# A change to a kernel

A Trainium2 kernel in Tile. Each change is traced through the code before it is run; then its result is given, and at the end why.

## The inputs

From the reference program:

~~~python
D_MODEL = 1024
BATCH = 1
SEQ = 512
DEPTH = 2
GRID_W = 64
CTX_LEN = 256
ROPE_BASE = 10000.0
LN_EPS = 1e-6
RMS_EPS = 1e-6
RET_HEADS = 4
RET_HEAD_DIM = 128
RET_WIDTH = RET_HEADS * RET_HEAD_DIM
RET_CHUNK = 128
MLA_HEADS = 4
MLA_Q_RANK = 384
MLA_KV_RANK = 256
MLA_NOPE = 128
MLA_ROPE = 64
MLA_V = 128
MLA_WIDTH = MLA_HEADS * MLA_V
ATTN_BLOCK = 128
LRU_WIDTH = 512
LRU_BLOCKS = 8
LRU_BLOCK = LRU_WIDTH // LRU_BLOCKS
LRU_C = 8.0
LRU_CONV = 4
SSD_HEADS = 8
SSD_HEAD_DIM = 64
SSD_WIDTH = SSD_HEADS * SSD_HEAD_DIM
SSD_GROUPS = 2
SSD_STATE = 128
SSD_CONV = 4
SSD_CHUNK = 128
SSD_XBC = SSD_WIDTH + 2 * SSD_GROUPS * SSD_STATE
N_BRANCH = 4
BRANCH_WIDTH = 512
D_FF = 2816
FFN_CONV = 3
DEEPNORM_ALPHA = (2 * DEPTH) ** 0.25
DEEPNORM_BETA = (8 * DEPTH) ** -0.25
IN_SPLITS = (N_BRANCH * D_MODEL, RET_WIDTH, RET_WIDTH, RET_WIDTH, RET_WIDTH, MLA_Q_RANK, MLA_KV_RANK, MLA_ROPE, LRU_WIDTH, LRU_WIDTH, SSD_WIDTH, SSD_XBC, 2 * SSD_HEADS)
IN_WIDTH = sum(IN_SPLITS)
~~~

The reference program's inputs, by name, type and shape:

~~~text
x: float32 [1, 512, 1024]
c: float32 [1, 1024]
ctx: float32 [1, 256, 1024]
c_ctx: float32 [1024]
ada_w: float32 [2, 1024, 6144]
ada_b: float32 [2, 6144]
w_in: float32 [2, 1024, 9424]
ret_decay: float32 [2, 2, 4]
ret_gn_w: float32 [2, 512]
ret_gn_b: float32 [2, 512]
mla_q_norm: float32 [2, 384]
mla_w_uq: float32 [2, 384, 768]
mla_kv_norm: float32 [2, 256]
mla_w_ukv: float32 [2, 256, 1024]
lru_conv_w: float32 [2, 4, 512]
lru_conv_b: float32 [2, 512]
lru_gate_w: float32 [2, 2, 2, 8, 64, 64]
lru_gate_b: float32 [2, 2, 2, 512]
lru_lambda: float32 [2, 2, 512]
ssd_conv_w: float32 [2, 4, 1024]
ssd_conv_b: float32 [2, 1024]
ssd_dt_bias: float32 [2, 2, 8]
ssd_a_log: float32 [2, 2, 8]
ssd_d: float32 [2, 8]
ssd_norm_w: float32 [2, 512]
w_branch: float32 [2, 4, 512, 1024]
w_out: float32 [2, 1024, 1024]
ln1_w: float32 [2, 1024]
ln1_b: float32 [2, 1024]
ffn_w_up: float32 [2, 1024, 5632]
ffn_conv_w: float32 [2, 3, 5632]
ffn_conv_b: float32 [2, 5632]
ffn_w_down: float32 [2, 2816, 1024]
ln2_w: float32 [2, 1024]
ln2_b: float32 [2, 1024]
~~~

## The kernel

This version passes the check below. Parts that the changes do not touch are left out, as marked.

~~~python
import numpy as np
import concourse.bass as bass
import concourse.tile as tile
from concourse import mybir
F32 = mybir.dt.float32
F32R = mybir.dt.float32r
AF = mybir.ActivationFunctionType
ALU = mybir.AluOpType
AX = mybir.AxisListType
PSUM = bass.MemoryType.PSUM
DRAM = bass.MemoryType.DRAM
P = 128
D = 1024
DEPTH = 2
SEQ = 512
CTX = 256
T = CTX + SEQ
NT = T // P
D_FF = 2816
NF = D_FF // P
LN_EPS = 1e-6
RMS_EPS = 1e-6
ALPHA = (2 * DEPTH) ** 0.25
RET_SCALE = 128 ** -0.5
MLA_SCALE = 192 ** -0.5
GELU_C = (2.0 / np.pi) ** 0.5
SEG_C = (0, CTX)
SEG_L = (CTX, SEQ)
N_SLOT = 32
N_SLOT_FF = 22
N_HALF = 14
_CO = {}
_n = 0
for _name, _w in (("ident", 128), ("cosr", 256), ("sinr", 256), ("cosm", 128), ("sinm", 128), ("posf", 128), ("posb", 128), ("mu", 128), ("ml", 128), ("rowf", 128), ("rowb", 128), ("col", 2), ("sel", 2)):
    _CO[_name] = (_n, _w)
    _n += _w
NCONST = _n
_PO = {}
# ... lines 39 to 42 left out
NPV = _n
NPR = 48
TCOPT = dict(schedule_with_timeline_sim=False)
def MARK(nc, name):
    pass
def trunk(tc, xin, cc, const, pv, pr, rows, ada_b, ada_w, w_in, w_uq, w_ukv, w_lg, w_br, w_out, w_up, w_dn, out):
    nc = tc.nc
    uid = [0]
    def nm(p):
        uid[0] += 1
        return f"{p}{uid[0]}"
    from contextlib import ExitStack
    with ExitStack() as ctx:
        E = ctx.enter_context
        cp = E(tc.tile_pool(name="cp", bufs=1))
        lp = E(tc.tile_pool(name="lp", bufs=1))
        sm = E(tc.tile_pool(name="sm", bufs=4))
        tp = E(tc.tile_pool(name="tp", bufs=4))
        wp = E(tc.tile_pool(name="wp", bufs=3))
        hp = E(tc.tile_pool(name="hp", bufs=16))
        cur = []
        dp = E(tc.tile_pool(name="dp", bufs=1, space=DRAM))
        pg = E(tc.tile_pool(name="pg", bufs=4, space=PSUM))
        pc = E(tc.tile_pool(name="pc", bufs=4, space=PSUM))
        act, dve, pool, pe, sy = nc.scalar, nc.vector, nc.gpsimd, nc.tensor, nc.sync
        def S(dt=F32, w=T):
            return cur[-1].tile([P, w], dt, tag="q" if w == 512 and len(cur) == 2 else "s", name=nm("s"), **({"bufs": N_HALF} if w == 512 and len(cur) == 2 else {}))
        def G():
            return pg.tile([P, 512], F32, tag="g", name=nm("g"))
        def C():
            return pc.tile([P, 512], F32, tag="c", name=nm("c"))
        def small(n, tag="sm", dt=F32):
            return sm.tile([P, n], dt, tag=tag, name=nm(tag))
        def T256(dt=F32, tag="t"):
            return tp.tile([P, 256], dt, tag=tag, name=nm("t"), bufs=3 if tag == "t" else 4)
        def tt(o, a, b, op):
            dve.tensor_tensor(out=o, in0=a, in1=b, op=op)
        def ts(o, a, s1, op0, s2=None, op1=None):
            if s2 is None:
                dve.tensor_scalar(out=o, in0=a, scalar1=s1, scalar2=None, op0=op0)
            else:
                dve.tensor_scalar(out=o, in0=a, scalar1=s1, scalar2=s2, op0=op0, op1=op1)
        def stt(o, a, s, b, op0, op1):
            dve.scalar_tensor_tensor(out=o, in0=a, scalar=s, in1=b, op0=op0, op1=op1)
        MUL, ADD, SUB, MAX, MIN = ALU.mult, ALU.add, ALU.subtract, ALU.max, ALU.min
        cst = cp.tile([P, NCONST], F32, name="cst")
        sy.dma_start(out=cst, in_=const)
        def K(name):
            o, w = _CO[name]
            return cst[:, o:o + w]
# ... lines 93 to 97 left out
        identr = cp.tile([16, 16], F32R, name="identr")
        act.copy(identr, ident[0:16, 0:16])
        nhalf = cp.tile([P, 16], F32, name="nhalf")
        dve.memset(nhalf, -0.5)
        def rpow(o, a):
            pool.tensor_tensor(out=o, in0=a, in1=nhalf[:, 0:a.shape[-1]], op=ALU.pow)
        def unit(ap, f=1024, shape=None):
            with tc.high_priority(offset=300):
                raw = wp.tile([P, 1024], F32, tag="wr", name=nm("wr"))
                sy.dma_start(out=raw[:, 0:f], in_=ap[:, 0:f])
                hi = wp.tile([P, 1024], F32R, tag="wh", name=nm("wh"))
                act.copy(hi[:, 0:f], raw[:, 0:f])
                lo = wp.tile([P, 1024], F32R, tag="wl", name=nm("wl"))
                tt(lo[:, 0:f], raw[:, 0:f], hi[:, 0:f].bitcast(F32), SUB)
            if shape is None:
                return hi, lo
            a, b = shape
            return (hi[:, 0:f].rearrange("p (a b) -> p a b", a=a), lo[:, 0:f].rearrange("p (a b) -> p a b", a=a))
        def split(src, hi, lo):
            act.copy(hi, src)
            tt(lo, src, hi.bitcast(F32), SUB)
        def mm3(o, sh, sl, mh, ml, start, stop):
            pe.matmul(o, lhsT=sh, rhs=mh, start=start, stop=False)
            pe.matmul(o, lhsT=sh, rhs=ml, start=False, stop=False)
            pe.matmul(o, lhsT=sl, rhs=mh, start=False, stop=stop)
        def fm(wh, wl, nk, x, segs):
            res = []
            for off, n in segs:
                ps = G()
                for k in range(nk):
                    xh, xl = x[k]
                    mm3(ps[:, 0:n], wh[:, k, :], wl[:, k, :], xh[:, off:off + n], xl[:, off:off + n], k == 0, k == nk - 1)
                res.append((ps, off, n))
            return res
# ... lines 132 to 151 left out
        def log1p_of(o, u, n):
            w = S()
            d, r, s, s2, h = (w[:, i * n:(i + 1) * n] for i in range(5))
            ts(d, u, 2.0, ADD)
            dve.reciprocal(r, d)
            tt(s, u, r, MUL)
            tt(s2, s, s, MUL)
            ts(h, s2, 2.0 / 17.0, MUL, 2.0 / 15.0, ADD)
            for k in (13, 11, 9, 7, 5, 3, 1):
                tt(h, h, s2, MUL)
                ts(h, h, 2.0 / k, ADD)
            tt(o, h, s, MUL)
        def exp_negabs(o, x, n):
            stt(o, x, -1.0, x, MUL, MIN)
            act.activation(out=o, in_=o, func=AF.Exp)
        cct = cp.tile([P, 16], F32, name="cct")
# ... lines 168 to 171 left out
        sc = cp.tile([P, 8, 4], F32R, name="sc")
# ... lines 173 to 175 left out
        modc = [cp.tile([P, 4, 2, 8], F32, name=f"modc{l}") for l in range(DEPTH)]
        modr = [dp.tile([2, 2, 2, 512], F32, name=f"modr{l}") for l in range(DEPTH)]
        sel = K("sel")
        MODV = {0: 0, 1: 1, 3: 2, 4: 3}
        def ada_block(l, b):
            r5 = sm.tile([5, 512], F32, tag="row", name=nm("r5"), bufs=2)
# ... lines 182 to 201 left out
            else:
                pe.matmul(p2[0:2, :], lhsT=sel[0:5, :], rhs=r5, start=True, stop=True)
                g2 = sm.tile([2, 512], F32, tag="row", name=nm("g2"), bufs=2)
                act.copy(g2, p2[0:2, :])
                sy.dma_start(out=modr[l][0 if vec == 2 else 1, :, half, :], in_=g2)
        def ada_all(l, blocks):
            for b in blocks:
                ada_block(l, b)
                yield
        def drain(g, n=10 ** 9):
            for _ in range(n):
                if next(g, "end") == "end":
                    return
        def ln_stats(halves, eps=LN_EPS):
            st = sm.tile([P, 2, 6], F32, tag="st", name=nm("st"))
            for i, h in enumerate(halves):
                dve.bn_stats(st[:, i, :], h)
            mv = small(2, "mv")
            dve.bn_aggr(mv, st)
            rs = small(2, "rs")
            ts(rs[:, 0:1], mv[:, 1:2], eps, ADD)
            rpow(rs[:, 1:2], rs[:, 0:1])
            return mv[:, 0:1], rs[:, 1:2]
        def to_hT(l, which, pair, xh, hT):
            strm = 1 if pair == 0 else 0
            t0 = 2 * pair * P
# ... lines 228 to 239 left out
        def new_hT():
            return [(hp.tile([P, T], F32R, tag="h", name=nm("hh")), hp.tile([P, T], F32R, tag="h", name=nm("hl"))) for _ in range(8)]
        def normalise(halves, dst):
            mu, rs = ln_stats(halves)
            for h, d in zip(halves, dst):
                ts(d, h, mu, SUB, rs, MUL)
        def load_gate(l, which, s):
            bc = {}
            for h in range(2):
                bc["g", s, h] = S(w=512)
                sy.dma_start(out=bc["g", s, h], in_=modr[l][which, s, h:h + 1, :].to_broadcast([P, 512]))
            return bc
        def load_bc(l, which):
            bc = load_gate(l, which, 0)
            for i, n in enumerate("wb"):
                for h in range(2):
                    t = S(w=512)
                    sy.dma_start(out=t, in_=rows[l, 2 * which + i:2 * which + i + 1, 512 * h:512 * (h + 1)].to_broadcast([P, 512]))
                    bc[n, h] = t
            return bc
# ... lines 260 to 297 left out
        def conv(ps, dst, wcol, bcol, taps):
            left = (taps - 1) // 2
            for p, off, n in ps:
                act.activation(out=dst[:, off:off + n], in_=p[:, 0:n], func=AF.Identity, bias=bcol, scale=wcol(left))
                for k in range(taps):
                    s = k - left
                    if s == 0:
                        continue
                    a, b = max(0, -s), n - max(0, s)
                    stt(dst[:, off + a:off + b], p[:, a + s:b + s], wcol(k), dst[:, off + a:off + b], MUL, ADD)
        def layer_prep(l):
            q = {}
            v = lp.tile([P, NPV], F32, tag="pv", name=nm("pv"))
            sy.dma_start(out=v, in_=pv[l])
            r = lp.tile([P, NPR], F32, tag="pr", name=nm("pr"))
            sy.dma_start(out=r, in_=pr[l:l + 1, :].to_broadcast([P, NPR]))
            def V(name, a=0, b=None):
                o, w = _PO[name]
                return v[:, o + a:o + (w if b is None else b)]
# ... lines 317 to 324 left out
            lg = lp.tile([P, 8], F32, tag="lgr", name=nm("lgr"))
# ... lines 326 to 329 left out
            l4 = lp.tile([P, 16], F32, tag="l4", name=nm("l4"))
# ... lines 331 to 333 left out
            gb = lp.tile([P, 16], F32, tag="gb", name=nm("gb"))
# ... lines 335 to 337 left out
            gn = lp.tile([P, 8], F32, tag="gn", name=nm("gn"))
# ... lines 339 to 341 left out
            scw = lp.tile([P, 40], F32, tag="scw", name=nm("scw"))
# ... lines 343 to 345 left out
            fcg = lp.tile([P, 88], F32, tag="fcg", name=nm("fcg"))
# ... lines 347 to 350 left out
            a = lp.tile([P, 1, 16], F32, tag="sa", name=nm("sa"))
            act.activation(out=a[:, 0, :], in_=r[:, 24:40], func=AF.Exp)
            ts(a[:, 0, :], a[:, 0, :], -1.0, MUL)
            q["a"] = a
            q["dskip"] = r[:, 40:48]
            return q
        def retention(q, W, hT, full):
            lg = q["lg"]
            dm = S(w=512).rearrange("p (a b) -> p a b", a=4)
            qd = [S(w=512).rearrange("p (a o b) -> p a o b", a=4, o=1) for _ in range(2)]
            kd = lp.tile([P, 8], F32, tag="kd", name=nm("kd"))
            cd = lp.tile([P, 8], F32, tag="cd", name=nm("cd"))
            for h in range(4):
# ... lines 364 to 368 left out
                tt(dm[:, h, :], t[:, 0:P], t[:, P:256], ADD)
                for d, rn in ((0, "rowf"), (1, "rowb")):
                    act.activation(out=qd[d][:, h, 0, :], in_=K(rn), func=AF.Exp, scale=lg[:, 4 * d + h:4 * d + h + 1])
                    act.activation(out=kd[:, 4 * d + h:4 * d + h + 1], in_=K("col")[:, d:d + 1], func=AF.Exp, scale=lg[:, 4 * d + h:4 * d + h + 1])
            ts(kd, kd, RET_SCALE, MUL)
            act.activation(out=cd, in_=lg, func=AF.Exp, scale=128.0)
            outs = []
            toks = list(range(NT))
            qch = toks if full else toks[2:]
            V = q["V"]
            vv = {}
            for h in range(4):
                us = [(unit(W(), shape=(4, 256)), 4) for _ in range(2)]
                ps = tm(us, 256, hT, (1, 2, 0))
                qs, ks = S(), S()
                q3 = qs.rearrange("p (a b) -> p a b", a=6)
# ... lines 385 to 389 left out
                if h % 2 == 0:
                    us = [(unit(W(), shape=(4, 256)), 4) for _ in range(2)]
                    ps = tm(us, 256, hT, (1, 2, 0))
                    for j in range(2):
                        t = S()
# ... lines 395 to 398 left out
                wh, wl = unit(W(), shape=(8, 128))
                gps = fm(wh, wl, 8, hT, [SEG_L] + ([SEG_C] if full else []))
                gs = S()
                for p, off, n in gps:
                    act.activation(out=gs[:, off:off + n], in_=p[:, 0:n], func=AF.Tanh, scale=0.5)
                    stt(gs[:, off:off + n], gs[:, off:off + n], 1.0, p[:, 0:n], ADD, MUL)
                for x3 in (q3, k3):
                    m = S(w=512).rearrange("p (a c b) -> p a c b", a=4, c=2)
                    x4 = x3[:, 2:6, :].rearrange("p a (c b) -> p a c b", c=2)
                    sin1 = sinr[:, :, 0, :]
                    tt(m[:, :, 0, :], x4[:, :, 1, :], sin1, MUL)
                    tt(m[:, :, 1, :], x4[:, :, 0, :], sin1, MUL)
                    tt(x4, x4, cosr.to_broadcast([P, 4, 2, 64]), MUL)
# ... lines 412 to 414 left out
                for src, dst in ((k3, kT), (q3, qT)):
                    for c0, cn in ((2, 4), (0, 2)):
                        if not full and c0 == 0:
                            continue
                        ps = C()
# ... lines 420 to 448 left out
                mv = sm.tile([P, 6, 2], F32, tag="mvr", name=nm("mvr"))
                rs = sm.tile([P, 2, 6], F32, tag="rsr", name=nm("rsr"))
                for c0, cn in ((2, 4),) + (((0, 2),) if full else ()):
# ... lines 452 to 480 left out
                    cs = slice(c0 * P, (c0 + cn) * P)
                    t = S(w=512)
                    act.activation(out=t[:, 0:cn * P], in_=yT[:, 0:cn * P], func=AF.Identity, bias=q["gn"][:, 4 + h:5 + h], scale=q["gn"][:, h:h + 1])
                    tt(gs[:, cs], gs[:, cs], t[:, 0:cn * P], MUL)
                    split(gs[:, cs], oT[0][:, cs], oT[1][:, cs])
                outs.append(oT)
            return outs
        def mla_proj(q, W, hT, full):
            V = q["V"]
            dt = lp.tile([P, 6, 16], F32, tag="dt", name=nm("dt"))
            a = {}
            b = {}
            for p in range(3):
                a[p] = S().rearrange("p (a b) -> p a b", a=2)
                b[p] = S().rearrange("p (a b) -> p a b", a=2)
            qp = (1, 2, 0) if full else (1, 2)
            us = [(unit(W(), shape=(4, 256)), 4) for _ in range(2)]
            ps = tm(us, 256, hT, qp)
            for p in qp:
                act.copy(a[p][:, :, 0:256], ps[p])
            us = [(unit(W(), 832, shape=(4, 208)), 4) for _ in range(2)]
            ps = tm(us, 208, hT, (1, 2, 0))
            for p in (1, 2, 0):
                if p in qp:
# ... lines 505 to 511 left out
            ss = sm.tile([P, 3, 12], F32, tag="ss", name=nm("ss"))
# ... lines 513 to 522 left out
            for p in range(3):
                for t in range(2):
                    i = 2 * p + t
                    if p in qp:
                        ts(a[p][:, t, :], a[p][:, t, :], ss[:, 2, i:i + 1], MUL)
                    ts(b[p][:, t, 0:256], b[p][:, t, 0:256], ss[:, 2, 6 + i:7 + i], MUL)
            lat = {}
            for name, src, nk, ps_, vn in (("kv", b, 2, (1, 2, 0), "kvn"), ("q", a, 3, qp, "qn")):
                for k in range(nk):
                    hi, lo = S(F32R), S(F32R)
                    lat[name, k] = (hi, lo)
                    for grp in ((1, 2), (0,)):
                        if grp[0] not in ps_:
                            continue
                        ps = C()
# ... lines 538 to 546 left out
            for p in (1, 2, 0):
# ... lines 548 to 562 left out
                ps = C()
                for t in range(2):
                    pe.transpose(ps[:, t * P:(t + 1) * P], z[:, t, 64:192], ident)
                    pe.transpose(ps[:, (2 + t) * P:(3 + t) * P], z[:, t, 0:128], ident)
                act.copy(kA[:, 2 * p * P:(2 * p + 2) * P], ps[:, 0:256])
                act.copy(kB[:, 2 * p * P:(2 * p + 2) * P], ps[:, 256:512])
            return lat, (kA, kB), dt
        def mla_core(q, WQ, WK, lat, kr, full):
            outs = []
            qp = (1, 2, 0) if full else (1, 2)
            segs = [SEG_L] + ([SEG_C] if full else [])
            ql = [lat["q", k] for k in range(3)]
            kl = [lat["kv", k] for k in range(2)]
            qn = []
            for u in range(2):
                wh, wl = unit(WQ(u), 768, shape=(6, 128))
                for j in range(2):
                    t = S()
                    for ps, off, n in fm(wh[:, 3 * j:3 * j + 3, :], wl[:, 3 * j:3 * j + 3, :], 3, ql, segs):
                        act.copy(t[:, off:off + n], ps[:, 0:n])
                    qn.append(t)
            us = [(unit(WQ(2), 768, shape=(3, 256)), 3)]
            ps = tm(us, 256, ql, qp)
            qr = [S(), S()]
# ... lines 587 to 612 left out
            wkh, wkl = unit(WK(0), shape=(8, 128))
            wvh, wvl = unit(WK(1), shape=(2, 512))
            vps = {}
            vt = [None] * 4
            kn = [None] * 4
            for h in range(4):
                kn[h] = S()
# ... lines 620 to 622 left out
                    cs = slice(256 * (h // 2), 256 * (h // 2) + 256)
                    vps = tm([((wvh[:, :, cs], wvl[:, :, cs]), 2)], 256, kl, (1, 2, 0))
                    for j in range(2):
                        vt[h + j] = S().rearrange("p (a b) -> p a b", a=6)
                        for p in range(3):
                            act.copy(vt[h + j][:, 2 * p:2 * p + 2, :], vps[p][:, :, j * P:(j + 1) * P])
            for h in range(4):
                k_r = kr[h % 2]
                q_r = qr[h // 2]
                oT = (S(F32R), S(F32R))
                for grp in ((2, 3, 4, 5),) + (((0, 1),) if full else ()):
                    ops = C()
                    for gi, t in enumerate(grp):
# ... lines 636 to 639 left out
                        for i, (off, n) in enumerate(ksegs):
                            ps = G()
                            pe.matmul(ps[:, 0:n], lhsT=qn[h][:, qs], rhs=kn[h][:, off:off + n], start=True, stop=False)
                            pe.matmul(ps[:, 0:n], lhsT=q_r[:, qs], rhs=k_r[:, off:off + n], start=False, stop=True)
                            dve.tensor_reduce(out=mx[:, i:i + 1], in_=ps[:, 0:n], axis=AX.X, op=MAX)
                            sps.append((ps, off, n))
# ... lines 646 to 669 left out
                            pe.matmul(ops[:, gi * P:(gi + 1) * P], lhsT=vt[h][:, j, :], rhs=pT[:, j, :], start=j == 0, stop=j == nk - 1)
                    n = len(grp) * P
                    o = grp[0] * P
                    act.copy(oT[0][:, o:o + n], ops[:, 0:n])
                    tt(oT[1][:, o:o + n], ops[:, 0:n], oT[0][:, o:o + n].bitcast(F32), SUB)
                outs.append(oT)
            return outs
        def lru(q, W, WG, hT, full):
            V = q["V"]
            outs = []
            lo_ = 0 if full else CTX
            osl = slice(lo_, T)
            gm = None
            for f in range(4):
                wh, wl = unit(W(), shape=(8, 128))
                ps = fm(wh, wl, 8, hT, [SEG_C, SEG_L])
                u = S()
                conv(ps, u, lambda k: V("lcw", 4 * k + f, 4 * k + f + 1), V("lcb", f, f + 1), 4)
                wh, wl = unit(W(), shape=(8, 128))
                gps = fm(wh, wl, 8, hT, ([SEG_C] if full else []) + [SEG_L])
                gg, t = S(), S()
                for p, off, n in gps:
                    act.copy(gg[:, off:off + n], p[:, 0:n])
                act.activation(out=t[:, osl], in_=gg[:, osl], func=AF.Square)
                ts(t[:, osl], t[:, osl], 0.044715, MUL, 1.0, ADD)
                tt(t[:, osl], t[:, osl], gg[:, osl], MUL)
                act.activation(out=t[:, osl], in_=t[:, osl], func=AF.Tanh, scale=GELU_C)
                stt(gg[:, osl], t[:, osl], 1.0, gg[:, osl], ADD, MUL)
                if f % 2 == 0:
                    gm = wp.tile([P, 1024], F32, tag="wr", name=nm("wg"))
                    sy.dma_start(out=gm, in_=WG(f // 2))
                g4 = gm.rearrange("p (a b) -> p a b", a=8)
                hh = []
                for d in range(2):
                    t0, t1, a_, = S(), S(), S()
                    for g, dst in ((0, t0), (1, t1)):
                        i = 4 * (f % 2) + 2 * d + g
                        j = 8 * d + 4 * g + f
                        for off, n in (SEG_C, SEG_L):
                            z = C()
                            pe.matmul(z[:, 0:n], lhsT=g4[:, i, :], rhs=u[:, off:off + n], start=True, stop=True)
                            act.activation(out=dst[:, off:off + n], in_=z[:, 0:n], func=AF.Tanh, scale=0.5, bias=q["gb"][:, j:j + 1])
                    c = 4 * d + f
                    nsp, psp = q["l4"][:, c:c + 1], q["l4"][:, 8 + c:9 + c]
                    act.activation(out=a_, in_=t0, func=AF.Exp, scale=nsp, bias=nsp)
                    act.activation(out=t0, in_=t0, func=AF.Tanh, scale=psp, bias=psp)
                    s = S()
                    tt(s, a_, a_, MUL)
                    stt(s, s, 1.0, t0, ADD, MUL)
                    act.activation(out=s, in_=s, func=AF.Sqrt, scale=0.25)
                    stt(t1, t1, 1.0, u, ADD, MUL)
                    tt(s, s, t1, MUL)
                    h_ = S()
                    if d == 0:
                        dve.tensor_tensor_scan(out=h_, data0=a_, data1=s, initial=0.0, op0=MUL, op1=ADD)
                    else:
                        dve.tensor_tensor_scan(out=h_[:, 0:CTX][:, ::-1], data0=a_[:, 0:CTX][:, ::-1], data1=s[:, 0:CTX][:, ::-1], initial=0.0, op0=MUL, op1=ADD)
                        dve.tensor_tensor_scan(out=h_[:, CTX:T][:, ::-1], data0=a_[:, CTX:T][:, ::-1], data1=s[:, CTX:T][:, ::-1], initial=h_[:, 0:1], op0=MUL, op1=ADD)
                    hh.append(h_)
                tt(hh[0][:, osl], hh[0][:, osl], hh[1][:, osl], ADD)
                stt(gg[:, osl], hh[0][:, osl], 0.5, gg[:, osl], MUL, MUL)
                oT = (S(F32R), S(F32R))
                split(gg[:, osl], oT[0][:, osl], oT[1][:, osl])
                outs.append(oT)
            return outs
        def ssd(q, W, hT, dt, full):
            V = q["V"]
            qch = list(range(6)) if full else [2, 3, 4, 5]
            dtt = lp.tile([P, 6, 16, 1], F32, tag="dtt", name=nm("dtt"))
            dt2 = dtt.rearrange("p c x o -> p c (x o)")
            w = S()
            x, e, lgp, dA = (w[:, i * 96:(i + 1) * 96] for i in range(4))
            x3 = x.rearrange("p (c x) -> p c x", c=6)
            tt(x3, dt, q["dtb"].rearrange("p (o x) -> p o x", o=1).to_broadcast([P, 6, 16]), ADD)
            exp_negabs(e, x, 96)
            log1p_of(lgp, e, 96)
# ... lines 746 to 748 left out
            ps = C()[:, 0:96].rearrange("p (c x) -> p c x", c=6)
            pe.matmul(ps[:, :, 0:8], lhsT=K("mu"), rhs=dA3[:, :, 0:8], start=True, stop=True)
            pe.matmul(ps[:, :, 8:16], lhsT=K("ml"), rhs=dA3[:, :, 8:16], start=True, stop=True)
            ac = lp.tile([P, 6, 16], F32, tag="ac", name=nm("ac"))
            dve.tensor_copy(ac, ps)
            ps = C()[:, 0:96].rearrange("p (c x) -> p c x", c=6)
            pe.matmul(ps[:, :, 0:8], lhsT=ident[:, P - 1:P].to_broadcast([P, P]), rhs=ac[:, :, 0:8], start=True, stop=True)
            pe.matmul(ps[:, :, 8:16], lhsT=ident[:, 0:1].to_broadcast([P, P]), rhs=ac[:, :, 8:16], start=True, stop=True)
            cdec = lp.tile([P, 6, 16, 1], F32, tag="cdec", name=nm("cdec"))
            wst = lp.tile([P, 6, 16, 1], F32, tag="wst", name=nm("wst"))
            eac = lp.tile([P, 6, 16, 1], F32, tag="eac", name=nm("eac"))
            w3 = wst.rearrange("p c x o -> p c (x o)")
            tt(w3, ps, ac, SUB)
            act.activation(out=cdec.rearrange("p c x o -> p c (x o)"), in_=ps, func=AF.Exp)
            act.activation(out=w3, in_=w3, func=AF.Exp)
            act.activation(out=eac.rearrange("p c x o -> p c (x o)"), in_=ac, func=AF.Exp)
            tt(w3, w3, dt2, MUL)
            acT = (sm.tile([16, T], F32R, tag="row", name=nm("acTh"), bufs=2), sm.tile([16, T], F32R, tag="row", name=nm("acTl"), bufs=2))
            for c0, cn in ((0, 3), (3, 3)):
                ps = C()
                for c in range(cn):
                    pe.transpose(ps[0:16, c * P:(c + 1) * P], ac[:, c0 + c, :], ident)
                cs = slice(c0 * P, (c0 + cn) * P)
                act.copy(acT[0][:, cs], ps[0:16, 0:cn * P])
                tt(acT[1][:, cs], ps[0:16, 0:cn * P], acT[0][:, cs].bitcast(F32), SUB)
            scw = q["scw"]
            ys = []
            for g in range(2):
                def xbc(i, segs):
                    wh, wl = unit(W(), shape=(8, 128))
                    ps = fm(wh, wl, 8, hT, segs)
                    u, t = S(), S()
                    conv(ps, u, lambda k: scw[:, 8 * k + i:8 * k + i + 1], scw[:, 32 + i:33 + i], 4)
                    sl = slice(segs[0][0], T)
                    act.activation(out=t[:, sl], in_=u[:, sl], func=AF.Tanh)
                    stt(u[:, sl], t[:, sl], 1.0, u[:, sl], ADD, MUL)
                    return u
# ... lines 786 to 795 left out
                for c0, cn in ((2, 4),) + (((0, 2),) if full else ()):
                    ps = C()
                    for c in range(cn):
                        cs = slice((c0 + c) * P, (c0 + c + 1) * P)
                        pe.matmul(ps[:, c * P:(c + 1) * P], lhsT=bT[:, cs], rhs=cT[:, cs], start=True, stop=True)
                    for d, mk in ((0, "mu"), (1, "ml")):
                        tt(cb[d][:, c0:c0 + cn, :], ps[:, 0:cn * P].rearrange("p (a b) -> p a b", a=cn), K(mk).rearrange("p (o b) -> p o b", o=1).to_broadcast([P, cn, P]), MUL)
                xt = [S().rearrange("p (a b) -> p a b", a=3) for _ in range(2)]
                for i in range(2):
                    xT = xbc(2 * g + i, both)
                    for s_ in range(2):
                        ps = C()
                        for c in range(3):
                            pe.transpose(ps[:, c * P:(c + 1) * P], xT[:, (3 * s_ + c) * P:(3 * s_ + c + 1) * P], ident)
                        act.copy(xt[s_][:, :, i * P:(i + 1) * P], ps[:, 0:384].rearrange("p (a b) -> p a b", a=3))
                st = []
                for d, order in ((0, (0, 1, 2, 3, 4, 5)), (1, (1, 0, 5, 4, 3, 2))):
                    sd = [S().rearrange("p (a b) -> p a b", a=3) for _ in range(2)]
                    st.append(sd)
                    h0 = 8 * d + 4 * g
                    for i, c in enumerate(order[:-1]):
                        xw = T256()
                        tt(xw.rearrange("p (h b) -> p h b", h=4), xt[c // 3][:, c % 3, :].rearrange("p (h b) -> p h b", h=4), wst[:, c, h0:h0 + 4, :].to_broadcast([P, 4, 64]), MUL)
                        ps = C()
                        pe.matmul(ps[:, 0:256], lhsT=bt[:, c, :], rhs=xw, start=True, stop=True)
                        nx = order[i + 1]
                        dst = sd[nx // 3][:, nx % 3, :]
                        if i == 0:
                            act.copy(dst, ps[:, 0:256])
                        else:
                            src = sd[c // 3][:, c % 3, :]
                            tt(dst.rearrange("p (h b) -> p h b", h=4), src.rearrange("p (h b) -> p h b", h=4), cdec[:, c, h0:h0 + 4, :].to_broadcast([P, 4, 64]), MUL)
                            tt(dst, dst, ps[:, 0:256], ADD)
                y = [S().rearrange("p (a b) -> p a b", a=3) for _ in range(2)]
                ys.append(y)
                for hl in range(4):
                    h = 4 * g + hl
                    hc = slice(hl * 64, (hl + 1) * 64)
                    xd = S().rearrange("p (d c b) -> p d c b", d=2, c=6)
                    gm = []
                    for d in range(2):
# ... lines 837 to 839 left out
                        L = S()
                        L3 = L.rearrange("p (a b) -> p a b", a=6)
                        for off, n in [SEG_L] + ([SEG_C] if full else []):
                            ps = C()
                            lt = identr[:, col:col + 1].to_broadcast([16, P])
                            pe.matmul(ps[:, 0:n], lhsT=lt, rhs=acT[0][:, off:off + n], start=True, stop=False)
                            pe.matmul(ps[:, 0:n], lhsT=lt, rhs=acT[1][:, off:off + n], start=False, stop=True)
                            for c in range(off // P, (off + n) // P):
                                ts(L3[:, c, :], ps[:, c * P - off:(c + 1) * P - off], ac[:, c, col:col + 1], SUB, 0.0, MIN)
# ... lines 849 to 853 left out
                    for c in qch:
                        pe.matmul(ps[:, c, :], lhsT=gm[0][:, c, :], rhs=xd[:, 0, c, :], start=True, stop=False)
                        pe.matmul(ps[:, c, :], lhsT=gm[1][:, c, :], rhs=xd[:, 1, c, :], start=False, stop=True)
                    for s_ in range(2):
                        c0 = max(3 * s_, qch[0])
                        a_, b_ = c0 - 3 * s_, 3
                        stt(y[s_][:, a_:b_, hc], xt[s_][:, a_:b_, hc], q["dskip"][:, h:h + 1], ps[:, c0:3 * s_ + 3, :], MUL, ADD)
                for c in qch:
                    ps = C()
                    ds = [d for d, z in ((0, 0), (1, 1)) if c != z]
                    for j, d in enumerate(ds):
                        pe.matmul(ps[:, j * 256:(j + 1) * 256], lhsT=cT[:, c * P:(c + 1) * P], rhs=st[d][c // 3][:, c % 3, :], start=True, stop=True)
                    yc = y[c // 3][:, c % 3, :]
                    for j, d in enumerate(ds):
                        h0 = 8 * d + 4 * g
                        t = T256()
                        tt(t.rearrange("p (h b) -> p h b", h=4), ps[:, j * 256:(j + 1) * 256].rearrange("p (h b) -> p h b", h=4), eac[:, c, h0:h0 + 4, :].to_broadcast([P, 4, 64]), MUL)
                        tt(yc, yc, t, ADD)
            ss = sm.tile([P, 4, 6], F32, tag="ssz", name=nm("ssz"))
            qp = (1, 2, 0) if full else (1, 2)
            for g in range(2):
                us = [(unit(W(), shape=(4, 256)), 4) for _ in range(2)]
                zp = tm(us, 256, hT, qp)
                for p in qp:
                    z = S(w=512)
# ... lines 879 to 884 left out
                        tt(yc, yc, z[:, t * 256:(t + 1) * 256], MUL)
                        act.activation(out=z[:, t * 256:(t + 1) * 256], in_=yc, func=AF.Square, accum_out=ss[:, g, c:c + 1])
            c0 = qch[0]
            tt(ss[:, 2, c0:], ss[:, 0, c0:], ss[:, 1, c0:], ADD)
            ts(ss[:, 2, c0:], ss[:, 2, c0:], 1.0 / 512, MUL, 4.0 * RMS_EPS, ADD)
            rpow(ss[:, 3, c0:], ss[:, 2, c0:])
            outs = []
            for g in range(2):
                for c in qch:
                    yc = ys[g][c // 3][:, c % 3, :]
                    ts(yc, yc, ss[:, 3, c:c + 1], MUL)
                for i in range(2):
                    f = 2 * g + i
                    oT = (S(F32R), S(F32R))
                    w = V("snw", f, f + 1)
                    for c0, cn in ((2, 4),) + (((0, 2),) if full else ()):
                        ps = C()
                        for c in range(cn):
                            pe.transpose(ps[:, c * P:(c + 1) * P], ys[g][(c0 + c) // 3][:, (c0 + c) % 3, i * P:(i + 1) * P], ident)
                        cs = slice(c0 * P, (c0 + cn) * P)
                        act.activation(out=oT[0][:, cs], in_=ps[:, 0:cn * P], func=AF.Copy, scale=w)
                        stt(oT[1][:, cs], ps[:, 0:cn * P], w, oT[0][:, cs].bitcast(F32), MUL, SUB)
                    outs.append(oT)
            return outs
        def merge(WG, WB, hT, bo, acc, first, last, full):
            allsl = slice(0 if full else CTX, T)
            segs = [SEG_L] + ([SEG_C] if full else [])
            bw = None
            for f in range(8):
                drain(ada_rest, 1)
                wh, wl = unit(WG(f), shape=(8, 128))
                gp = fm(wh, wl, 8, hT, segs)
                if f % 2 == 0:
                    bw = unit(WB(f // 2), shape=(8, 128))
                o = 4 * (f % 2)
                bp = fm(bw[0][:, o:o + 4, :], bw[1][:, o:o + 4, :], 4, bo, segs)
                t = S()
                for (p, off, n), (b, _, _) in zip(gp, bp):
                    sl = slice(off, off + n)
                    act.activation(out=t[:, sl], in_=p[:, 0:n], func=AF.Tanh, scale=0.5)
                    stt(t[:, sl], t[:, sl], 1.0, b[:, 0:n], ADD, MUL)
                if first:
                    acc.append(dp.tile([P, T], F32, name=nm("acc")))
                else:
                    r = S()
                    sy.dma_start(out=r[:, allsl], in_=acc[f][:, allsl])
                    tt(t[:, allsl], t[:, allsl], r[:, allsl], ADD)
                if last:
                    hi, lo = S(F32R), S(F32R)
                    act.activation(out=hi[:, allsl], in_=t[:, allsl], func=AF.Copy, scale=0.5)
                    stt(lo[:, allsl], t[:, allsl], 0.5, hi[:, allsl].bitcast(F32), MUL, SUB)
                    acc[f] = (hi, lo)
                else:
                    sy.dma_start(out=acc[f][:, allsl], in_=t[:, allsl])
        def phase(n):
            cur[:] = [None] * (n - 1) + [None]
            cm = tc.tile_pool(name=nm("ph"), bufs=(N_SLOT, N_SLOT_FF)[n - 1], reuse_waits="tile")
            cur[-1] = cm.__enter__()
            return cm
        ph = phase(1)
        res = [xin[t * P:(t + 1) * P, :] for t in range(NT)]
        prep = layer_prep(0)
        xin_sb = {}
        hT = new_hT()
        def first_pair(pair):
            xs = []
            for a in range(2):
                hs = []
                for h in range(2):
                    t = S(w=512)
                    sy.dma_start(out=t, in_=res[2 * pair + a][:, 512 * h:512 * (h + 1)])
                    hs.append(t)
                normalise(hs, hs)
                xs.append(hs)
            return xs
        first = {p: first_pair(p) for p in range(3)}
# ... lines 961 to 963 left out
        from itertools import chain
        ada_rest = chain(ada_all(0, (4, 5, 8, 9, 6, 7, 10, 11)), ada_all(1, (2, 3, 0, 1, 4, 5, 8, 9, 6, 7, 10, 11)))
        for l in range(DEPTH):
            full = l < DEPTH - 1
            pairs = (1, 2, 0) if full else (1, 2)
            wi = [0]
            def W():
                wi[0] += 1
                return w_in[l, wi[0] - 1]
            def WGate(b):
                return lambda f: w_in[l, 42 + 8 * b + f]
            def WBr(b):
                return lambda u: w_br[l, b, u]
            acc = []
            MARK(nc, f"ret{l}")
            ro = retention(prep, W, hT, full)
            MARK(nc, f"mlaproj{l}")
            lat, kr, dt = mla_proj(prep, W, hT, full)
            MARK(nc, f"merge0{l}")
            merge(WGate(0), WBr(0), hT, ro, acc, True, False, full)
            MARK(nc, f"mlacore{l}")
            mo = mla_core(prep, lambda u: w_uq[l, u], lambda u: w_ukv[l, u], lat, kr, full)
            MARK(nc, f"ssd{l}")
            so = ssd(prep, W, hT, dt, full)
            MARK(nc, f"merge1{l}")
            merge(WGate(1), WBr(1), hT, mo, acc, False, False, full)
            MARK(nc, f"lru{l}")
            lo_ = lru(prep, W, lambda u: w_lg[l, u], hT, full)
            MARK(nc, f"merge3{l}")
            merge(WGate(3), WBr(3), hT, so, acc, False, False, full)
            MARK(nc, f"merge2{l}")
            merge(WGate(2), WBr(2), hT, lo_, acc, False, True, full)
            MARK(nc, f"wout{l}")
            sl = slice(0 if full else CTX, T)
            aT = acc
            bc = load_bc(l, 0)
            hT2 = new_hT()
            mid = [None] * NT
            for p in pairs:
                if p == 0:
                    bc.update(load_gate(l, 0, 1))
                for a in range(2):
                    mid[2 * p + a] = dp.tile([P, D], F32, name=nm("mid"))
                ps = tm_wide(lambda k: unit(w_out[l, k]), 8, lambda k: [(aT[k][0][:, (2 * p + a) * P:(2 * p + a + 1) * P], aT[k][1][:, (2 * p + a) * P:(2 * p + a + 1) * P]) for a in range(2)])
                to_hT(l, 1, p, post_norm(p, ps, res, bc, mid, True), hT2)
            MARK(nc, f"up{l}")
            ph.__exit__(None, None, None)
            ph = phase(2)
            V = prep["V"]
# ... lines 1013 to 1036 left out
            for p in pairs:
                if p == 0:
                    bc.update(load_gate(l, 1, 1))
                for a in range(2):
                    t = 2 * p + a
                    new[t] = dp.tile([P, D], F32, name=nm("new")) if full else out[(t - 2) * P:(t - 1) * P, :]
                def xsl(k):
                    with tc.high_priority(offset=300):
                        hi, lo = T256(F32R, "v"), T256(F32R, "v")
                        split(sv[k][:, 2 * p * P:(2 * p + 2) * P], hi, lo)
                    return [(hi[:, a * P:(a + 1) * P], lo[:, a * P:(a + 1) * P]) for a in range(2)]
# ... lines 1048 to 1060 left out
    def put(name, a):
        o, w = _CO[name]
        c[:a.shape[0], o:o + w] = a
# ... lines 1064 to 1082 left out
def _pack(inputs):
    a = {k: np.asarray(v) for k, v in inputs.items()}
    L = DEPTH
    r = {}
    def kt(w, cols):
        w = w[:, cols]
        return w.reshape(w.shape[0] // P, P, -1).transpose(1, 0, 2)
    def fl(x):
        return np.ascontiguousarray(x).reshape(P, -1)
    def pad(x):
        o = np.zeros((P, 1024), np.float32)
        o[:, :x.shape[1]] = x
        return o
# ... lines 1096 to 1100 left out
    def col(x):
        return np.moveaxis(x.reshape(*x.shape[:-1], -1, P), -1, 0).reshape(P, -1)
# ... lines 1103 to 1106 left out
        pvs.append(np.concatenate([col(g[n]) for n in ("ret_gn_w", "ret_gn_b", "mla_q_norm", "mla_kv_norm", "lru_conv_w", "lru_conv_b", "lru_gate_b", "lru_lambda", "ssd_conv_w", "ssd_conv_b", "ssd_norm_w")] + [col(fcw), col(g["ffn_conv_b"])], 1))
# ... lines 1108 to 1110 left out
        def fmu(c0):
            us.append(fl(kt(wi, ar(c0, c0 + P))))
        def tmu(cols):
            m = kt(wi, cols)
            for u in range(2):
                us.append(pad(fl(m[:, 4 * u:4 * u + 4])))
# ... lines 1117 to 1160 left out
_ORDER = ["xin", "cc", "const", "pv", "pr", "rows", "ada_b", "ada_w", "w_in", "w_uq", "w_ukv", "w_lg", "w_br", "w_out", "w_up", "w_dn"]
def kernel(**inputs):
# ... lines 1163 to 1167 left out
    for name in _ORDER:
        x = np.ascontiguousarray(packed[name])
        arrays[f"in_{name}_dram"] = x
        args.append(nc.dram_tensor(f"in_{name}_dram", x.shape, mybir.dt.from_np(x.dtype), kind="ExternalInput").ap())
    args.append(nc.dram_tensor("out_0_dram", (SEQ, D), F32, kind="ExternalOutput").ap())
# ... lines 1173 to 1177 left out
~~~

## The check

Each version is built for the chip and then run in the instruction-level simulator with its race detector on. The run must end, and the outputs must be finite and agree with the reference within bounds. A version can fail by a data race, a semaphore race, a deadlock, NaN or inf, wrong values, a read of memory that it has not written, or a refusal by the build. The simulator fills memory that was never written with NaN and refuses most reads of bytes that still belong to an earlier tile. Tile gives a tile its slot at its first write; tiles of one tag take their slots in the order in which the code first writes them, while other ready work may be reordered; a deadlock over slots is found when the kernel is built. The race detector takes semaphore waits and drains, with what follows from them, as order. Queue order serves between TensorE's matmuls and transposes, except in the row-tile case below; on another engine it does not order a compute instruction's write after an earlier compute instruction's read, whatever the distance. It also counts as data races, when nothing orders them, two engines on one PSUM bank and 32-partition quadrant, reads included; two matmuls from different row tiles of one tiling mode into one bank and quadrant; and two Pool instructions in which different Q7 cores both read or both write the same 16 partitions, the cores being counted from each operand's start partition. A wait on an engine's compute instruction covers its earlier compute instructions. Most reads of SBUF or PSUM bytes last written under another tensor's name are refused, padding included.

## Change 1, to the kernel above

~~~diff
--- before.py
+++ after.py
@@ -27,6 +27,8 @@
 SEG_C = (0, CTX)
 SEG_L = (CTX, SEQ)
 N_SLOT = 32
+F_RET, F_MLAP, F_MLAU, F_MLAC = 0, 40, 40, 0
+F_SSD0, F_SSDS, F_SSDH, F_SSDI, F_LRU = 0, 10, 10, 10, 10
 N_SLOT_FF = 22
 N_HALF = 14
 _CO = {}
@@ -354,7 +356,7 @@
             q["a"] = a
             q["dskip"] = r[:, 40:48]
             return q
-        def retention(q, W, hT, full):
+        def retention(q, W, hT, full, outs):
             lg = q["lg"]
             dm = S(w=512).rearrange("p (a b) -> p a b", a=4)
             qd = [S(w=512).rearrange("p (a o b) -> p a o b", a=4, o=1) for _ in range(2)]
@@ -372,7 +374,6 @@
                     act.activation(out=kd[:, 4 * d + h:4 * d + h + 1], in_=K("col")[:, d:d + 1], func=AF.Exp, scale=lg[:, 4 * d + h:4 * d + h + 1])
             ts(kd, kd, RET_SCALE, MUL)
             act.activation(out=cd, in_=lg, func=AF.Exp, scale=128.0)
-            outs = []
             toks = list(range(NT))
             qch = toks if full else toks[2:]
             V = q["V"]
@@ -402,6 +403,7 @@
                 for p, off, n in gps:
                     act.activation(out=gs[:, off:off + n], in_=p[:, 0:n], func=AF.Tanh, scale=0.5)
                     stt(gs[:, off:off + n], gs[:, off:off + n], 1.0, p[:, 0:n], ADD, MUL)
+                yield 0
                 for x3 in (q3, k3):
                     m = S(w=512).rearrange("p (a c b) -> p a c b", a=4, c=2)
                     x4 = x3[:, 2:6, :].rearrange("p a (c b) -> p a c b", c=2)
@@ -484,10 +486,9 @@
                     tt(gs[:, cs], gs[:, cs], t[:, 0:cn * P], MUL)
                     split(gs[:, cs], oT[0][:, cs], oT[1][:, cs])
                 outs.append(oT)
-            return outs
-        def mla_proj(q, W, hT, full):
+                yield F_RET
+        def mla_proj(q, W, hT, full, lat, kr, dt):
             V = q["V"]
-            dt = lp.tile([P, 6, 16], F32, tag="dt", name=nm("dt"))
             a = {}
             b = {}
             for p in range(3):
@@ -526,7 +527,7 @@
                     if p in qp:
                         ts(a[p][:, t, :], a[p][:, t, :], ss[:, 2, i:i + 1], MUL)
                     ts(b[p][:, t, 0:256], b[p][:, t, 0:256], ss[:, 2, 6 + i:7 + i], MUL)
-            lat = {}
+            yield F_MLAP
             for name, src, nk, ps_, vn in (("kv", b, 2, (1, 2, 0), "kvn"), ("q", a, 3, qp, "qn")):
                 for k in range(nk):
                     hi, lo = S(F32R), S(F32R)
@@ -566,9 +567,9 @@
                     pe.transpose(ps[:, (2 + t) * P:(3 + t) * P], z[:, t, 0:128], ident)
                 act.copy(kA[:, 2 * p * P:(2 * p + 2) * P], ps[:, 0:256])
                 act.copy(kB[:, 2 * p * P:(2 * p + 2) * P], ps[:, 256:512])
-            return lat, (kA, kB), dt
-        def mla_core(q, WQ, WK, lat, kr, full):
-            outs = []
+            kr += [kA, kB]
+            yield F_MLAP
+        def mla_core(q, WQ, WK, lat, kr, full, outs):
             qp = (1, 2, 0) if full else (1, 2)
             segs = [SEG_L] + ([SEG_C] if full else [])
             ql = [lat["q", k] for k in range(3)]
@@ -626,6 +627,7 @@
                         vt[h + j] = S().rearrange("p (a b) -> p a b", a=6)
                         for p in range(3):
                             act.copy(vt[h + j][:, 2 * p:2 * p + 2, :], vps[p][:, :, j * P:(j + 1) * P])
+            yield F_MLAU
             for h in range(4):
                 k_r = kr[h % 2]
                 q_r = qr[h // 2]
@@ -673,10 +675,9 @@
                     act.copy(oT[0][:, o:o + n], ops[:, 0:n])
                     tt(oT[1][:, o:o + n], ops[:, 0:n], oT[0][:, o:o + n].bitcast(F32), SUB)
                 outs.append(oT)
-            return outs
-        def lru(q, W, WG, hT, full):
+                yield F_MLAC
+        def lru(q, W, WG, hT, full, outs):
             V = q["V"]
-            outs = []
             lo_ = 0 if full else CTX
             osl = slice(lo_, T)
             gm = None
@@ -695,6 +696,7 @@
                 tt(t[:, osl], t[:, osl], gg[:, osl], MUL)
                 act.activation(out=t[:, osl], in_=t[:, osl], func=AF.Tanh, scale=GELU_C)
                 stt(gg[:, osl], t[:, osl], 1.0, gg[:, osl], ADD, MUL)
+                yield 0
                 if f % 2 == 0:
                     gm = wp.tile([P, 1024], F32, tag="wr", name=nm("wg"))
                     sy.dma_start(out=gm, in_=WG(f // 2))
@@ -726,13 +728,13 @@
                         dve.tensor_tensor_scan(out=h_[:, 0:CTX][:, ::-1], data0=a_[:, 0:CTX][:, ::-1], data1=s[:, 0:CTX][:, ::-1], initial=0.0, op0=MUL, op1=ADD)
                         dve.tensor_tensor_scan(out=h_[:, CTX:T][:, ::-1], data0=a_[:, CTX:T][:, ::-1], data1=s[:, CTX:T][:, ::-1], initial=h_[:, 0:1], op0=MUL, op1=ADD)
                     hh.append(h_)
+                    yield F_LRU
                 tt(hh[0][:, osl], hh[0][:, osl], hh[1][:, osl], ADD)
                 stt(gg[:, osl], hh[0][:, osl], 0.5, gg[:, osl], MUL, MUL)
                 oT = (S(F32R), S(F32R))
                 split(gg[:, osl], oT[0][:, osl], oT[1][:, osl])
                 outs.append(oT)
-            return outs
-        def ssd(q, W, hT, dt, full):
+        def ssd(q, W, hT, dt, full, outs):
             V = q["V"]
             qch = list(range(6)) if full else [2, 3, 4, 5]
             dtt = lp.tile([P, 6, 16, 1], F32, tag="dtt", name=nm("dtt"))
@@ -808,6 +810,7 @@
                         for c in range(3):
                             pe.transpose(ps[:, c * P:(c + 1) * P], xT[:, (3 * s_ + c) * P:(3 * s_ + c + 1) * P], ident)
                         act.copy(xt[s_][:, :, i * P:(i + 1) * P], ps[:, 0:384].rearrange("p (a b) -> p a b", a=3))
+                yield F_SSD0
                 st = []
                 for d, order in ((0, (0, 1, 2, 3, 4, 5)), (1, (1, 0, 5, 4, 3, 2))):
                     sd = [S().rearrange("p (a b) -> p a b", a=3) for _ in range(2)]
@@ -826,6 +829,7 @@
                             src = sd[c // 3][:, c % 3, :]
                             tt(dst.rearrange("p (h b) -> p h b", h=4), src.rearrange("p (h b) -> p h b", h=4), cdec[:, c, h0:h0 + 4, :].to_broadcast([P, 4, 64]), MUL)
                             tt(dst, dst, ps[:, 0:256], ADD)
+                yield F_SSDS
                 y = [S().rearrange("p (a b) -> p a b", a=3) for _ in range(2)]
                 ys.append(y)
                 for hl in range(4):
@@ -858,6 +862,7 @@
                         c0 = max(3 * s_, qch[0])
                         a_, b_ = c0 - 3 * s_, 3
                         stt(y[s_][:, a_:b_, hc], xt[s_][:, a_:b_, hc], q["dskip"][:, h:h + 1], ps[:, c0:3 * s_ + 3, :], MUL, ADD)
+                    yield F_SSDH
                 for c in qch:
                     ps = C()
                     ds = [d for d, z in ((0, 0), (1, 1)) if c != z]
@@ -869,6 +874,7 @@
                         t = T256()
                         tt(t.rearrange("p (h b) -> p h b", h=4), ps[:, j * 256:(j + 1) * 256].rearrange("p (h b) -> p h b", h=4), eac[:, c, h0:h0 + 4, :].to_broadcast([P, 4, 64]), MUL)
                         tt(yc, yc, t, ADD)
+                yield F_SSDI
             ss = sm.tile([P, 4, 6], F32, tag="ssz", name=nm("ssz"))
             qp = (1, 2, 0) if full else (1, 2)
             for g in range(2):
@@ -888,7 +894,6 @@
             tt(ss[:, 2, c0:], ss[:, 0, c0:], ss[:, 1, c0:], ADD)
             ts(ss[:, 2, c0:], ss[:, 2, c0:], 1.0 / 512, MUL, 4.0 * RMS_EPS, ADD)
             rpow(ss[:, 3, c0:], ss[:, 2, c0:])
-            outs = []
             for g in range(2):
                 for c in qch:
                     yc = ys[g][c // 3][:, c % 3, :]
@@ -905,13 +910,12 @@
                         act.activation(out=oT[0][:, cs], in_=ps[:, 0:cn * P], func=AF.Copy, scale=w)
                         stt(oT[1][:, cs], ps[:, 0:cn * P], w, oT[0][:, cs].bitcast(F32), MUL, SUB)
                     outs.append(oT)
-            return outs
+                yield 0
         def merge(WG, WB, hT, bo, acc, first, last, full):
             allsl = slice(0 if full else CTX, T)
             segs = [SEG_L] + ([SEG_C] if full else [])
             bw = None
             for f in range(8):
-                drain(ada_rest, 1)
                 wh, wl = unit(WG(f), shape=(8, 128))
                 gp = fm(wh, wl, 8, hT, segs)
                 if f % 2 == 0:
@@ -936,6 +940,7 @@
                     acc[f] = (hi, lo)
                 else:
                     sy.dma_start(out=acc[f][:, allsl], in_=t[:, allsl])
+                yield (11.7 if full else 7.8) + (3.5 if next(ada_rest, 1) is None else 0)
         def phase(n):
             cur[:] = [None] * (n - 1) + [None]
             cm = tc.tile_pool(name=nm("ph"), bufs=(N_SLOT, N_SLOT_FF)[n - 1], reuse_waits="tile")
@@ -975,24 +980,39 @@
             def WBr(b):
                 return lambda u: w_br[l, b, u]
             acc = []
+            credit = [0.0]
+            fill = []
+            def weave(gen, last=False):
+                for c in gen:
+                    credit[0] += c
+                    while fill and credit[0] > 0:
+                        d = next(fill[0], None)
+                        if d is None:
+                            fill.pop(0)
+                        else:
+                            credit[0] -= d
+                    if not fill:
+                        credit[0] = min(credit[0], 0.0)
+            def queue(b, o, first=False, last=False):
+                fill.append(merge(WGate(b), WBr(b), hT, o, acc, first, last, full))
+            ro, mo, so, lo_, lat, kr = [], [], [], [], {}, []
+            dt = lp.tile([P, 6, 16], F32, tag="dt", name=nm("dt"))
             MARK(nc, f"ret{l}")
-            ro = retention(prep, W, hT, full)
+            weave(retention(prep, W, hT, full, ro))
+            queue(0, ro, first=True)
             MARK(nc, f"mlaproj{l}")
-            lat, kr, dt = mla_proj(prep, W, hT, full)
-            MARK(nc, f"merge0{l}")
-            merge(WGate(0), WBr(0), hT, ro, acc, True, False, full)
+            weave(mla_proj(prep, W, hT, full, lat, kr, dt))
             MARK(nc, f"mlacore{l}")
-            mo = mla_core(prep, lambda u: w_uq[l, u], lambda u: w_ukv[l, u], lat, kr, full)
+            weave(mla_core(prep, lambda u: w_uq[l, u], lambda u: w_ukv[l, u], lat, kr, full, mo))
+            queue(1, mo)
             MARK(nc, f"ssd{l}")
-            so = ssd(prep, W, hT, dt, full)
-            MARK(nc, f"merge1{l}")
-            merge(WGate(1), WBr(1), hT, mo, acc, False, False, full)
+            weave(ssd(prep, W, hT, dt, full, so))
+            queue(3, so)
             MARK(nc, f"lru{l}")
-            lo_ = lru(prep, W, lambda u: w_lg[l, u], hT, full)
-            MARK(nc, f"merge3{l}")
-            merge(WGate(3), WBr(3), hT, so, acc, False, False, full)
-            MARK(nc, f"merge2{l}")
-            merge(WGate(2), WBr(2), hT, lo_, acc, False, True, full)
+            weave(lru(prep, W, lambda u: w_lg[l, u], hT, full, lo_))
+            queue(2, lo_, last=True)
+            MARK(nc, f"rest{l}")
+            weave(iter([1e9]))
             MARK(nc, f"wout{l}")
             sl = slice(0 if full else CTX, T)
             aT = acc
~~~

### Trace

1. The hunks, in order.
   - Constants: `F_RET`, `F_MLAP` and the rest, the credit given at each yield.
   - `retention`: becomes a generator, appends to the caller's `outs`, yields 0 and `F_RET`.
   - `mla_proj`: the `dt` tile (pool `lp`) is made by the caller; `lat` and `kr` are filled in place; two yields of 40.
   - `mla_core`: one yield of 40 after `kn`/`vt`, then four of 0.
   - `lru`: yields 0, then 10 per direction, with `gm` (tag "wr") held across them.
   - `ssd`: yields 0 after `xt`, 10 after `st`, 10 per head, 10 per group, 0 per output group.
   - `merge`: a generator; the ada block moves from the head of trip f to its end, inside the yield expression; `bw` (tags "wh", "wl") is held across a yield.
   - Main loop: `weave` and `queue` run merge trips at the yields. Tags concerned: "s" (32 slots), "wr/wh/wl" (3), "g" and "c" (4 each), and `sm`'s "row" (2, through `ada_block`).

2. Generator plumbing. `queue(0, ro, first=True)` comes after the retention weave, so `ro` holds four pairs. `mo`, `so` and `lo_` are also queued after their weaves end. `fill` is served from index 0, so merges run in order 0, 1, 3, 2, and each `acc[f]` is appended by merge 0 before later merges read it. `weave(iter([1e9]))` runs whatever is left. `lat` is filled before `mla_core` starts, and `kr += [kA, kB]` mutates the caller's list. These close.

3. Ada count. `ada_rest` chains 8 and 12 blocks, 20 in all, and each merge trip runs `next(ada_rest, 1)`. Layer 0 has 32 trips, so all 20 are issued before `load_bc(0, 0)`. The first eight are layer 0's and ride on merge 0. A block yields `None`, so each of these trips costs 11.7 + 3.5 = 15.2.

4. Credit in layer 0, by hand.
   - Retention: all yields are 0 and `fill` is empty; credit 0.
   - `mla_proj`, first yield: 40, 24.8, 9.6, -5.6, so f = 0, 1, 2. Second yield: 34.4, 19.2, 4.0, -11.2, so f = 3, 4, 5.
   - `mla_core`, `F_MLAU`: 28.8, 13.6, -1.6, so f = 6, 7. The four `F_MLAC` are 0; credit stays at -1.6, with the exhausted merge 0 still in `fill`.
   Eight ada blocks are used. The next is block 2 of layer 1.

5. "s" slots: does `mla_core` overflow with `ro` still alive? Before its first yield, `ro` 8, `lat` 10, `kr` 2, `qn` 4 and `qr` 2 make 26 plus temporaries. After `ps = tm(us, 256, ql, qp)` the six "q" lat tiles have no later reader, so with `kn` 4 and `vt` 4 the count is 8 + 4 + 2 + 4 + 2 + 8 = 28. Some temporaries lie in lines left out, so the headroom is only bounded, but no printed line exceeds 32.

6. Weight slots: `bw` is kept from an even f to the next odd f. With it, a two-unit `us` list makes three "wh" tiles against 3 slots. At the printed yields `ssd` keeps no unit, since `xbc` and the `z` units are consumed before the next yield; `mla_core` has used `wvh` by `F_MLAU`. The gate unit of the next trip can take a slot released by a finished unit. `gm` takes one "wr" slot of three and the raws are transient. This closes.

7. "row" slots. In `ssd`: `acT = (sm.tile([16, T], F32R, tag="row", ..., bufs=2), sm.tile([16, T], F32R, tag="row", ..., bufs=2))`. Both slots are taken once the transposes are copied out. The last readers are `pe.matmul(ps[:, 0:n], lhsT=lt, rhs=acT[0]...)` and its `acT[1]` partner, inside the head loop of both g = 0 and g = 1.
   `ada_block` begins `r5 = sm.tile([5, 512], F32, tag="row", name=nm("r5"), bufs=2)`, and its else branch adds `g2` of the same tag. Before the change, the blocks of `ada_rest` ran only in merges, none of which sat inside `ssd`. Does one now run while `acT` is alive?

8. Continue the credit into `ssd` with merge 1 queued. g = 0: `F_SSD0` leaves -1.6. `F_SSDS` gives 8.4; `next` on merge 0 returns the default and it is popped; credit is still positive, so merge 1 f = 0 runs and issues ada block 2 of layer 1; credit -6.8. This yield stands before the g = 0 head loop, hence before every head-loop read of `acT`.
   Heads: 3.2 to -12 (block 3); -2; 8 to -7.2 (block 0); 2.8 to -12.4 (block 1). `F_SSDI`: -2.4. g = 1: `F_SSD0` -2.4; `F_SSDS` 7.6 to -7.6 (block 4). The g = 1 heads still have to read `acT`.

9. Could the hidden part of `ada_block` avoid writing `r5` for block 2? Part of its body is left out. The printed else branch, with vec 2 or 5 (`MODV` holds 0, 1, 3, 4), reads `rhs=r5` and writes `g2`. From `half` and `vec`, block 4 appears to be vec 2, half 0; the index lines themselves are not printed. By step 8 that block falls before the g = 1 heads, so even if the other branch left `r5` unwritten, the conflict would be met there.

10. Can the scheduler dodge the wait by running the head loops first? `r5`'s first write needs a slot of `acTh` or `acTl`, released only after the g = 1 head matmuls. `p2` reads `r5`, so it waits too. `p2`'s pool is not printed. If it is `C()`, the heads' own `ps = C()` tiles come later in that tag and cannot be first written before it. If it is `G()`, the g = 1 `xbc` calls, or merge 1's later `fm` calls, need later "g" tiles. For block 2 at g = 0, `xbc` of g = 1 is stuck behind `p2`, its `u` is a tile of "s" written after `ps`, and every g = 1 head tile `xd` and `L` is later in tag "s".
    For block 4, the next merge trip's gate `fm` would stand behind `p2` in "g", and its `t = S()` would precede the later heads' "s" tiles. Either way the last `acT` reads wait on `r5` and `r5` waits on them: a cycle, independent of timing.

11. Remaining places, briefly. "ssd" slots of "s": `mo` 8 was already alive there, and merge adds only `t` and `r`. `lru`: `so` 8, partial `lo_` and the direction temporaries stay below 32 on the printed lines. No operand changes engine or memory, and PSUM tiles of separate banks are still ordered by tags.

12. Weighing. The slot cycle on tag "row" is the one certain fault. It is met when the layer 0 program is scheduled, before any value is produced. The forecast is that the build finds a deadlock: `r5` of an ada block woven into `ssd` needs a "row" slot held by `acT`, whose later readers stand behind it.

Verdict before the run: it deadlocks (chance of passing: 4 in 100).

### Result

The version deadlocked.

~~~text
DeadlockException: Deadlock detected!
Tile pv2854_16506 (needed by I-16507, InstDMACopy from kernel.py::313) is waiting for a slot of tag 'pv' of pool 'lp' (bufs=1); all of that tag's slots are held by pv3_102.
Tile pr2855_16508 (needed by I-16509, InstDMACopy from kernel.py::315) is waiting for a slot of tag 'pr' of pool 'lp' (bufs=1); all of that tag's slots are held by pr4_104.
Tile r51040_5936 (needed by I-5937, InstDMACopy from kernel.py::184) is waiting for a slot of tag 'row' of pool 'sm' (bufs=2); all of that tag's slots are held by acTh959_5444, acTl960_5445.
Tile wh1083_6154 (needed by I-6155, InstTensorCopy from kernel.py::111) is waiting for a slot of tag 'wh' of pool 'wp' (bufs=3); all of that tag's slots are held by wh1034_5897, wh1077_6134, wh1080_6144.
Tile g1071_6107 (needed by I-6108, InstMatmult from kernel.py::122) is waiting for a slot of tag 'g' of pool 'pg' (bufs=4); all of that tag's slots are held by g1041_5938, g1068_6044, g1069_6069, g1070_6094.
Tile wr1110_6335 (needed by I-6336, InstDMACopy from kernel.py::109) is waiting for a slot of tag 'wr' of pool 'wp' (bufs=3); all of that tag's slots are held by wr1082_6152, wr1085_6162, wr1105_6279.
If the tiles on a line above must be live at the same time, raise bufs= for their tag or give some of them another tag.
  line 1193, in kernel: with tile.TileContext(nc) as tc:
~~~

## Trying a fix

Step 8, with steps 7 and 10, found this: r51040 is the row tile of the ada block on merge 1's first trip, at the g = 0 F_SSDS yield, and acTh959 and acTl960 hold both row slots. Ada blocks must stay out of acT's life.

~~~diff
--- before.py
+++ after.py
@@ -180,4 +180,5 @@
         sel = K("sel")
         MODV = {0: 0, 1: 1, 3: 2, 4: 3}
+        ada_hold = [False]
         def ada_block(l, b):
             r5 = sm.tile([5, 512], F32, tag="row", name=nm("r5"), bufs=2)
@@ -766,4 +767,5 @@
             act.activation(out=eac.rearrange("p c x o -> p c (x o)"), in_=ac, func=AF.Exp)
             tt(w3, w3, dt2, MUL)
+            ada_hold[0] = True
             acT = (sm.tile([16, T], F32R, tag="row", name=nm("acTh"), bufs=2), sm.tile([16, T], F32R, tag="row", name=nm("acTl"), bufs=2))
             for c0, cn in ((0, 3), (3, 3)):
@@ -876,4 +878,5 @@
                         tt(yc, yc, t, ADD)
                 yield F_SSDI
+            ada_hold[0] = False
             ss = sm.tile([P, 4, 6], F32, tag="ssz", name=nm("ssz"))
             qp = (1, 2, 0) if full else (1, 2)
@@ -941,5 +944,5 @@
                 else:
                     sy.dma_start(out=acc[f][:, allsl], in_=t[:, allsl])
-                yield (11.7 if full else 7.8) + (3.5 if next(ada_rest, 1) is None else 0)
+                yield (11.7 if full else 7.8) + (3.5 if not ada_hold[0] and next(ada_rest, 1) is None else 0)
         def phase(n):
             cur[:] = [None] * (n - 1) + [None]
~~~

No r5 or g2 is now traced between acT and its last reader, while merge trips still weave into ssd. Eight blocks ride on merge 0 and the other twelve fit the sixteen trips of merges 3 and 2, before layer 1 needs them. No tile or slot is added. The risk is a second slot cycle in lru, where gm holds one wr slot and ada blocks now run, or in left-out lines. Passing is likelier than not. Chance of passing: 82 in 100.

The patched version passed the check.

The run confirms that the build gets past the slot cycle and the outputs pass; the patched version was not run on a chip. The patch cures the fault and keeps the merge trips in `ssd`, but gives up ada blocks there: merges 3 and 2 issue all twelve. "Ada blocks must stay out of acT's life" is too strong, since storage outside tag "row" would also break the wait. That `r51040` belongs to merge 1's first trip is likely, not printed.

## Why change 1 failed

The deciding rule is that a tile of a full tag waits until the last reader of one of the tiles holding its slots has run, so the build deadlocks if each holder's last reader itself waits on the waiting tile, whether through data or through the order of slots in another tag. `ssd` takes both "row" slots for `acT`, and `ada_block` needs the same tag. Before the change, `drain(ada_rest, 1)` ran only in whole merges, outside `ssd`, and `acT` had its last reads before the next block. After it, the head loops that read `acT` need "c" tiles that come after the block's `p2`, which likely has that tag and reads `r5`; its allocation is among the lines left out.

On a chip. The build stops while the instructions are being ordered, so no program exists and nothing reaches a chip.

The trace in hindsight. Steps 7 and 8 decided it, and their credit sums and the count of eight earlier ada blocks hold.

Step 9 guessed at block 4's vector. The cause does not rest on that guess: the waiting tile is an `r5`, which either kind of block makes, and it likely belongs to block 2, the first inside `ssd`.

Step 10 argued both pools for `p2` from lines left out. The message shows a 'g' tile, `g1041_5938`, likely the block's accumulator, already holding a slot. The other three holders, `g1068` to `g1070`, come later in the code than the block, and a `p2` of tag 'g' still waiting for `r5` would have kept them unwritten. So the `G()` branch likely does not apply, and the `C()` branch does. The message does not print why those three holders stay.

Step 5's headroom also rested on unseen temporaries; the patched version passed without a change to tag "s".

To carry over. When generators interleave a helper into another routine's body, list the tags and `bufs` the helper shares with tiles that routine keeps alive across its yields, and check that, when such a tag is full, the last readers of at least one of the tiles holding its slots do not wait on the helper's waiting tile, through data or through slots of another tag. Later slots that do not depend on that tile are harmless.
